# A change to a kernel

A Trainium2 kernel in raw Bass. Each change is traced through the code before it is run; then its result is given, and at the end why.

## The inputs

From the reference program:

~~~python
D_MODEL = 1024
BATCH = 1
SEQ = 1024
DEPTH = 2
DEC_BATCH = 8
DEC_SEQ = 1
PAST_LEN = 2048
PAGE_SIZE = 128
N_A = DEPTH // 2
N_B = DEPTH - N_A
GLA_HEADS = 4
GLA_DK = D_MODEL // 2 // GLA_HEADS
GLA_DV = (3 * D_MODEL // 4) // GLA_HEADS
GLA_QK = GLA_HEADS * GLA_DK
GLA_V = GLA_HEADS * GLA_DV
GLA_RANK = 16
GLA_TAU = 16.0
GLA_CHUNK = 64
HEAD_DIM = 64
DIL_KV_HEADS = 4
DIL_PAIRS = ((128, 1), (512, 4), (2048, 16))
N_GROUPS = len(DIL_PAIRS)
WIN_MAX = max(w for w, _ in DIL_PAIRS)
B_Q = N_GROUPS * DIL_KV_HEADS * HEAD_DIM
B_KV = DIL_KV_HEADS * HEAD_DIM
MEM_TOKENS = 256
MEM_HEADS = 4
MEM_Q = MEM_HEADS * HEAD_DIM
A_SPLITS = [GLA_QK, 2 * GLA_QK, 2 * GLA_QK + GLA_V, 2 * GLA_QK + 2 * GLA_V,
            2 * GLA_QK + 2 * GLA_V + GLA_RANK]
A_IN = 2 * GLA_QK + 2 * GLA_V + GLA_RANK + MEM_Q
A_OUT = GLA_V + MEM_Q
B_IN = B_Q + MEM_Q
B_OUT = B_KV + MEM_Q
D_FF = -(-8 * D_MODEL // (3 * 256)) * 256
ROPE_THETA = 10000.0
EPS = 1e-6
def setup_inputs(seed: int = 0) -> dict:
    key = jax.random.key(seed)
    ks = iter(jax.random.split(key, 32))
    def nrm(shape, scale):
        return jax.random.normal(next(ks), shape, jnp.float32) * scale
    def gain(shape):
        return 1.0 + nrm(shape, 0.05)
    win_rows = min(WIN_MAX, PAST_LEN)
    return {
        "x_prompt": nrm((BATCH, SEQ, D_MODEL), 1.0),
        "x_sample": nrm((DEC_BATCH, DEC_SEQ, D_MODEL), 1.0),
        "state_gla": nrm((N_A, DEC_BATCH, GLA_HEADS, GLA_DK, GLA_DV), 0.5),
        "cache_win_k": nrm((DEC_BATCH, win_rows, DIL_KV_HEADS, HEAD_DIM), 1.0),
        "cache_win_v": nrm((DEC_BATCH, win_rows, DIL_KV_HEADS, HEAD_DIM), 1.0),
        "cache_mem_k": nrm((DEPTH, DEC_BATCH, MEM_TOKENS, MEM_HEADS, HEAD_DIM), 1.0),
        "cache_mem_v": nrm((DEPTH, DEC_BATCH, MEM_TOKENS, MEM_HEADS, HEAD_DIM), 1.0),
        "mem_prompt": nrm((BATCH, MEM_TOKENS, D_MODEL), 1.0),
        "norm1": gain((DEPTH, D_MODEL)),
        "norm2": gain((DEPTH, D_MODEL)),
        "a_w_in": nrm((N_A, D_MODEL, A_IN), D_MODEL ** -0.5),
        "a_w_gate2": nrm((N_A, GLA_RANK, GLA_QK), GLA_RANK ** -0.5),
        "a_b_gate": nrm((N_A, GLA_QK), 0.1),
        "a_g_onorm": gain((N_A, GLA_DV)),
        "a_w_out": nrm((N_A, A_OUT, D_MODEL), A_OUT ** -0.5),
        "kv_norm": gain((D_MODEL,)),
        "w_kv": nrm((D_MODEL, 2 * B_KV), D_MODEL ** -0.5),
        "g_k": gain((HEAD_DIM,)),
        "b_w_in": nrm((N_B, D_MODEL, B_IN), D_MODEL ** -0.5),
        "b_g_q": gain((N_B, HEAD_DIM)),
        "b_w_out": nrm((N_B, B_OUT, D_MODEL), B_OUT ** -0.5),
        "mem_norm": gain((DEPTH, D_MODEL)),
        "w_mem_kv": nrm((DEPTH, D_MODEL, 2 * MEM_Q), D_MODEL ** -0.5),
        "g_mem_q": gain((DEPTH, HEAD_DIM)),
        "g_mem_k": gain((DEPTH, HEAD_DIM)),
        "w_ffn_gu": nrm((DEPTH, D_MODEL, 2 * D_FF), D_MODEL ** -0.5),
        "w_ffn_down": nrm((DEPTH, D_FF, D_MODEL), D_FF ** -0.5),
    }
def setup_inputs(seed=0):
    import zlib
    import numpy as np
    out = dict(_drawn_inputs(seed))
    spreads = {}
    factors = {'b_g_q': 8.0, 'g_mem_q': 8.0}
    for name, (base, spread) in spreads.items():
        noise = np.random.default_rng([zlib.crc32(name.encode()), seed]).standard_normal(out[name].shape)
        drawn = base * np.exp(spread * noise) if base else spread * noise
        out[name] = __import__('jax').numpy.asarray(drawn.astype(out[name].dtype))
    for name, factor in factors.items():
        out[name] = (out[name] * factor).astype(out[name].dtype)
    return out
~~~

## The kernel

This version passes the check below. Parts that the changes do not touch are left out, as marked.

~~~python
from contextlib import ExitStack
import numpy as np
import concourse.bass as bass
from concourse import mybir
F32 = mybir.dt.float32
F32R = mybir.dt.float32r
BF16 = mybir.dt.bfloat16
U8 = mybir.dt.uint8
ACT = mybir.ActivationFunctionType
ALU = mybir.AluOpType
AX = mybir.AxisListType
P = 128
D = 1024
KT = D // P
SEQ, NB = 1024, 8
T = SEQ + NB
CH = T // 3
NCH = 3
MEM = 256
HD = 64
H = 4
DV = 192
NBLK = SEQ // P
FF = 2816
JFF = FF // (2 * P)
EPS = 1e-6
WSLOT = 3
NWIN = 129
GROUPS = ((P, 1), (512, 4), (2048, 16))
A_M, A_R, A_Q, A_K, A_V, A_G = range(0, 2), (2,), range(3, 7), range(7, 11), range(11, 17), range(17, 23)
NA_IN = 23
B_M, B_K, B_Q, B_V = range(0, 2), range(2, 4), range(4, 10), range(10, 12)
NB_IN = 12
NB_NORM = 30
U_MEM = 0
U_AIN = U_MEM + 8
U_AOUT = U_AIN + NA_IN
U_FFA = U_AOUT + KT
U_KV = U_FFA + 6 * JFF
U_BOUT = U_KV + NB_IN
U_FFB = U_BOUT + 4
NUNIT = U_FFB + 6 * JFF
G_N1, G_N2, G_KV, G_MN = 0, 16, 32, 40
G_MQ, G_MK, G_Q, G_K, G_ON, G_BIAS = 56, 58, 60, 61, 62, 64
NG = 68
def chunk(c):
    return slice(c * CH, (c + 1) * CH)
NCST = 776
def steps_of(nt):
    return [(t, c) for c in range(NCH) for t in range(3)] + [(t, c) for t in range(3, nt) for c in range(NCH)]
def tokens_of(view, g, blk):
    if g == 0:
        return view[:, blk * P:(blk + 1) * P]
    if g == 1:
        r, nb = blk % 4, blk // 4
        return view[:, r + 512 * nb:r + 512 * nb + 509:4]
    return view[:, blk:blk + SEQ - 7:8]
def tokens_of4(view, g, b):
    if g == 0:
        return view[:, 512 * b:512 * b + 512].rearrange("p (n m) -> p n m", n=4)
    if g == 1:
        return view[:, 512 * b:512 * b + 512].rearrange("p (m r) -> p r m", r=4)
    return view[:, 0:SEQ].rearrange("p (m c) -> p c m", c=8)[:, 4 * b:4 * b + 4]
def key_blocks(g, blk):
    before = {0: blk - 1 if blk >= 1 else None, 1: blk - 4 if blk >= 4 else None, 2: None}[g]
    return ([(before, True)] if before is not None else []) + [(blk, False)]
W_STEPS = [(0, range(0, 4), 0, False), (0, range(4, 8), 0, False), (0, range(1, 4), 1, True), (0, range(4, 8), 1, True),
           (1, range(0, 4), 0, False), (1, range(4, 8), 0, False), (1, range(4, 8), 4, True),
           (2, range(0, 4), 0, False), (2, range(4, 8), 0, False)]
NW = len(W_STEPS)
def trunk_program(nc, x_d, mem_d, w_d, cst_d, lvl_d, tri_d, gain_d, gate2_d, sel_d, rope_d, state_d,
# ... lines 72 to 74 left out
    with ctx:
        def at(name, shape, offset, dt=F32):
            return nc.alloc_sbuf_tensor_at(name, shape, dt, offset=offset)
        def bank(i):
            return ctx.enter_context(nc.psum_tensor(f"bank{i}", [P, 512], F32))
        def sem(name):
            return ctx.enter_context(nc.semaphore(name))
        ROW = T * 4
        O_W = 16512
# ... lines 84 to 86 left out
        O_X = O_W + 36864
        x_hi = at("x_hi", [P, KT, T], O_X, F32R)
        x_lo = at("x_lo", [P, KT, T], O_X + KT * ROW, F32R)
        O_H = O_X + 2 * KT * ROW
        h = at("h", [P, KT, T], O_H)
        O_C = O_H + KT * ROW
# ... lines 93 to 103 left out
        O_L = O_C + 18144
# ... lines 105 to 119 left out
        gate2 = at("gate2", [16, 512], O_H + 5 * ROW + 3072)
        lvl = at("lvl", [P, 8, P], O_H + 5 * ROW + 9376, U8)
        lvl_raw = at("lvl_raw", [P, 8, P], O_X + 34816)
        q_b = at("q_b", [P, 6, T], O_L)
        mq_b = at("mq_b", [P, 2, T], O_L + 6 * ROW)
# ... lines 125 to 160 left out
        O_G = O_X + 6 * ROW
# ... lines 162 to 180 left out
        g_spill = nc.dram_tensor("g_spill", [P, 6, T], F32, kind="Internal").ap()
        s_wg = sem("w_scaled")
        s_w = [sem(f"w_landed{i}") for i in range(WSLOT)]
        s_whi, s_wlo, s_wused = sem("w_hi_made"), sem("w_split"), sem("w_used")
        s_cst, s_gain, s_lvl_in, s_lvl, s_mem = sem("constants_landed"), sem("gains_landed"), sem("level_masks_landed"), sem("level_masks_cast"), sem("mem_landed")
        s_x = [sem(f"x_landed{c}") for c in range(NCH)]
        s_zero = sem("zero_set")
# ... lines 188 to 228 left out
        HN_MK, HN_MQA = 0, 4
        HEAD_A = ([(mk_raw[:, i // 2, i % 2], G_MK + i // 2, mk_t[:, i // 2, i % 2]) for i in range(4)]
                  + [(mq_a[:, i % 2, chunk(i // 2)], G_MQ, mq_a[:, i % 2, chunk(i // 2)]) for i in range(2 * NCH)])
        STEPS_A, STEPS_B, STEPS_AO = steps_of(NA_IN), steps_of(NB_IN), steps_of(KT)
        MEM_TURN = range(6, 10)
        STEPS_BO = [(t, c) for t in range(KT) for c in range(NCH)]
        def dest_b(t):
            if t in B_M:
                return mq_b[:, t - B_M[0]], G_MQ + 1
            if t in B_K:
                return k_b[:, t - B_K[0]], G_K
            if t in B_Q:
                return q_b[:, t - B_Q[0]], G_Q
            return v_b[:, t - B_V[0]], None
        HEAD_B = [(dest_b(t)[0][:, chunk(c)], dest_b(t)[1], c) for t, c in STEPS_B[:NB_NORM]]
        ROPE_B = [i for i, (t, c) in enumerate(STEPS_B[:NB_NORM]) if t not in B_M]
        HN_B = 10
        MEM_AT = ([12 + 3 * i for i in range(NBLK)], [6 + 3 * i for i in range(NBLK)])
        GATE_STEP = MEM_AT[0][-1] + 7
        MM_AIN = 0
        MM_AOUT = MM_AIN + 2 * NA_IN
        MM_FFA = MM_AOUT + 2 * KT
        MM_FF = 4 * 2 + 23
        MM_KV = MM_FFA + MM_FF * JFF
        MM_BOUT = MM_KV + 2 * NB_IN
        MM_FFB = MM_BOUT + 20
        EV_KV = 8 + 3 * NA_IN
        EV_END = EV_KV + 3 * NB_IN
        NLEV = 7
        MEM_SAMPLES_AT = [(0, 1), (0, 2), (1, 0), (1, 1)]
        def diagonal(blk, src_shape):
            n = src_shape[1]
            return bass.AP(blk[:].tensor, blk[:].offset, [[n * NB * 32, P], [NB * 32, n], [36, NB], [1, 4]])
        NSTEP = NLEV + 2
        TAU = 16.0
        def halves(t2d, s):
            v = t2d.rearrange("p (n h s) -> p n h s", h=2, s=s)
            return v[:, :, 0], v[:, :, 1]
        HK = KT // 2
        def norm_half(n, half):
            return 2 * n + half
        def tile_ready(eng, mm0, u0, t, c):
            if c < NCH - 1:
                eng.wait_ge(s_mm, mm0 + (3 * c + t if t < 3 else 2 * t + c) + 1)
            else:
                eng.wait_ge(s_wused, u0 + t + 1)
        block = ctx.enter_context(nc.Block())
        @block.sync
        def _(sp):
            for s in range(WSLOT):
                sp.dma_start(w_raw[:, s], w_d[s]).then_inc(s_w[s], 16)
            with sp.Fori(1, NUNIT // WSLOT) as g:
                for s in range(WSLOT):
                    sp.wait_ge(s_wlo, WSLOT * g + (s + 1 - WSLOT))
                    sp.dma_start(w_raw[:, s], w_d[bass.ds(WSLOT * g + s, 1)].rearrange("a p n -> p (a n)")).then_inc(s_w[s], 16)
            for u in range(NUNIT // WSLOT * WSLOT, NUNIT):
                sp.wait_ge(s_wlo, u + 1 - WSLOT)
                sp.dma_start(w_raw[:, u % WSLOT], w_d[u]).then_inc(s_w[u % WSLOT], 16)
        @block.gpsimd
        def _(pool):
            def split(s, landed, made, used):
                pool.wait_ge(s_w[s], landed)
                if used is not None:
                    pool.wait_ge(s_wused, used)
                nc.gpsimd.tensor_tensor(w_hi[:, s], w_raw[:, s], zero[:].broadcast_to([P, 1024]), ALU.add).then_inc(s_whi, 1)
                pool.wait_ge(s_whi, made)
                nc.gpsimd.tensor_tensor(w_lo[:, s], w_raw[:, s], w_hi[:, s].bitcast(F32), ALU.subtract).then_inc(s_wlo, 1)
# ... lines 296 to 300 left out
            G_GLA = (U_AOUT + 2) // WSLOT
# ... lines 302 to 345 left out
            def product(out, parts, middle=None):
                n = len(parts)
                for i, (wh, wl, xh, xl) in enumerate(parts):
                    if middle and i == n // 2:
                        pe.wait_ge(*middle)
                    pe.matmul(out, wh, xh, start=(i == 0), stop=False)
                    pe.matmul(out, wh, xl, start=False, stop=False)
                    mm = pe.matmul(out, wl, xh, start=False, stop=(i == n - 1))
                return mm
            def tile_parts(s, cols, nk=KT, base=0, row=0):
                def w(t, k):
                    return t[:, s, base + k * P:base + (k + 1) * P]
                return [(w(w_hi, k), w(w_lo, k), x_hi[:, row + k, cols], x_lo[:, row + k, cols]) for k in range(nk)]
            def norm_sum(n, nk, width):
                pe.wait_ge(s_fold, n + 1)
                if n >= 2:
                    pe.wait_ge(s_ln, n - 1)
                for k in range(nk):
                    src = sq[:, k, 0:width] if nk > 1 else sq[:, (n - 1) % NCH, 0:width]
                    mm = pe.matmul(banks[6 + n % 2][:, 0:width], ones, src, start=(k == 0), stop=(k == nk - 1))
                mm.then_inc(s_sum, 1)
            def head_sum(i, width):
                pe.wait_ge(s_hsq, i + 1)
                if i >= 1:
                    pe.wait_ge(s_hln, i)
                pe.matmul(banks[6][:, 0:width], head_ones, hsq[:, i % 2, 0:width], start=True, stop=True).then_inc(s_hsum, 1)
            def mem_tile(t):
                pe.wait_ge(s_wlo, U_MEM + t + 1)
                if t == 0:
                    pe.wait_ge(s_ml0, 1)
                if t == 4:
                    pe.wait_ge(s_lo, 1)
                if t >= 6:
                    pe.wait_ge(s_ev, t - 5)
                li, c0 = t // 4, T - 2 * MEM
                mm = product(banks[t % 6][:, 0:MEM], tile_parts((U_MEM + t) % WSLOT, slice(c0 + li * MEM, c0 + (li + 1) * MEM)))
                mm.then_inc(s_wused, 1)
# ... lines 383 to 425 left out
            def step_product(u0, ev0, norm, n, t, c):
                if c == 0 or t < 3:
                    pe.wait_ge(s_wlo, u0 + t + 1)
                middle = None
                if n < 9:
                    pe.wait_ge(s_lo, norm_half(norm + c, 0))
                    middle = s_lo, norm_half(norm + c, 1)
                pe.wait_ge(s_ev, ev0 + max(n - 2, 0))
                mm = product(banks[n % 3][:, 0:CH], tile_parts((u0 + t) % WSLOT, chunk(c)), middle)
                mm.then_inc(s_mm if c < NCH - 1 else s_wused, 1)
            def gate_products(hh):
                if hh == 0:
                    pe.wait_ge(s_gate2, 16)
                    pe.wait_ge(s_pok, NBLK)
                    pe.wait_ge(s_ptk, 2 * NBLK)
                elif hh == 1:
                    pe.wait_ge(s_zb, 3)
                else:
                    pe.wait_ge(s_oe, 4 * (hh - 1))
                for c in range(NCH):
                    pe.matmul(banks[(3 if hh == 0 else 4) + c][:, 0:CH], gate2[:, hh * P:(hh + 1) * P], glr[:, chunk(c)],
                              start=True, stop=True).then_inc(s_z, 1)
# ... lines 448 to 477 left out
            def mem_samples(L, part):
                bk = banks[7]
                if part == 0:
                    pe.wait_ge(s_qb, 4 * L + 4)
                    pe.wait_ge(s_cache, 48 * (L + 1))
                    pe.wait_ge(s_vt, 18)
                    for t in range(2):
                        for b in range(NB):
                            mm = pe.matmul(bk[0:32, 0:MEM], q_blk[:, t, b], ck[:, t, b], start=(t + b == 0), stop=(t == 1 and b == NB - 1))
                    mm.then_inc(s_dsc, 1)
                if part == 1:
                    pe.wait_ge(s_dpn, 2 * L + 1)
                    for kt in range(2):
                        mm = pe.transpose(bk[:, MEM + kt * 32:MEM + (kt + 1) * 32], dp[:, kt * P:(kt + 1) * P], ident[0:32, 0:32])
                    mm.then_inc(s_dpt, 1)
                if part == 2:
                    pe.wait_ge(s_dptk, L + 1)
                    for b in range(NB):
                        for kt in range(2):
                            mm = pe.matmul(bk[0:32, 0:MEM], p_blk[:, kt, b], cv[kt][:, b], start=(b + kt == 0), stop=(b == NB - 1 and kt == 1))
                    mm.then_inc(s_dpo, 1)
                if part == 3:
                    pe.wait_ge(s_dpn, 2 * L + 2)
                    for t in range(2):
                        mm = pe.matmul(bk[:, MEM + 64 + t * NB:MEM + 64 + (t + 1) * NB], dp[:, t * P:(t + 1) * P], smp_col, start=True, stop=True)
                    mm.then_inc(s_dpo, 1)
# ... lines 504 to 521 left out
            def state_updates(hh):
                pe.wait_ge(s_kt, 2 * hh + 2)
                pe.wait_ge(s_zb, 3 * min(hh + 2, H))
                pe.wait_ge(s_dpok, 1)
                if hh >= 1:
                    pe.wait_ge(s_oe, 4 * hh)
                for b in range(NBLK):
                    pe.matmul(banks[4 + b // 2][:, (b % 2) * DV:(b % 2 + 1) * DV], k_tok[:, b], v_tok[:, b, hh * DV:(hh + 1) * DV],
                              start=True, stop=True).then_inc(s_kv, 1)
            def outs(hh):
                half = slice(HD * (hh % 2), HD * (hh % 2) + HD)
                pe.wait_ge(s_cp, NBLK * (hh + 1))
                pe.wait_ge(s_st, NBLK * (hh + 1))
                for b in range(NBLK):
                    cols = slice((b % 4) * P, (b % 4 + 1) * P)
                    for e0, e1, out in ((0, P, banks[4 + b // 4][:, cols]), (P, DV, banks[6 + b // 4][half, cols])):
                        mm = pe.matmul(out, v_tok[:, b, hh * DV + e0:hh * DV + e1], s_accs[hh % 2][:, b], start=True, stop=(b == 0))
                        if b >= 1:
                            mm = pe.matmul(out, st[:, b - 1, e0:e1], q_dec[:, b * P:(b + 1) * P], start=False, stop=True)
                mm.then_inc(s_go, 1)
# ... lines 542 to 574 left out
            def sample_updates(hh):
                pe.wait_ge(s_sk1, hh + 1)
                if hh == 0:
                    pe.wait_ge(s_oln, H)
                if hh == 1:
                    pe.wait_ge(s_skk, 1)
                if hh >= 2:
                    pe.wait_ge(s_soe, 2 * (hh - 1))
                for b in range(NB):
                    mm = pe.matmul(banks[4 * (hh % 2) + b // 2][:, (b % 2) * DV:(b % 2 + 1) * DV], k_one[:, hh, b],
                                   vs_a[:, hh * DV:(hh + 1) * DV], start=True, stop=True)
                mm.then_inc(s_su, 1)
            def sample_outs(hh):
                half = slice(HD * (hh % 2), HD * (hh % 2) + HD)
                pe.wait_ge(s_sn, 8 * (hh + 1))
                for b in range(NB):
                    pe.matmul(banks[4 * (hh % 2)][:, b:b + 1], st_smp[:, hh, b, 0:P], q_a[:, hh, SEQ + b:SEQ + b + 1], start=True, stop=True)
                    mm = pe.matmul(banks[4 * (hh % 2) + 1][half, b:b + 1], st_smp[:, hh, b, P:DV], q_a[:, hh, SEQ + b:SEQ + b + 1],
                                   start=True, stop=True)
                mm.then_inc(s_so, 1)
# ... lines 595 to 614 left out
            def after_outs(c):
                pe.wait_ge(s_clo, 2 * (c + 1))
                pe.wait_ge(s_oln, 2 * H)
            def between_outs(n):
                if n == 0:
                    out_sums(2)
                if n == 3:
                    pe.wait_ge(s_oln, H * NCH)
# ... lines 623 to 813 left out
            def after_mix(c):
                if c == 0:
                    pe.wait_ge(s_wok, 2 * H)
                    pe.wait_ge(s_woc, 2 * H)
                pe.wait_ge(s_clo, 2 * NCH + 2 * (c + 1))
# ... lines 819 to 821 left out
        def _(act):
# ... lines 823 to 828 left out
            def rstd_of(bank_, out, scale, log_sem, exp_sem, n):
                nc.scalar.activation(out, bank_, ACT.Ln, scale=scale, bias=EPS).then_inc(log_sem, 1)
                act.wait_ge(log_sem, n + 1)
                nc.scalar.activation(out, out, ACT.Exp, scale=-0.5).then_inc(exp_sem, 1)
            def square(i, n, src, width):
                if n >= 1:
                    act.wait_ge(s_sum, n)
                nc.scalar.activation(sq[:, :, 0:width], src, ACT.Square).then_inc(s_sq, 1)
            def norm_rstd(n, width, out):
                act.wait_ge(s_sum, n + 1)
                if n >= 1:
                    act.wait_ge(s_xt, max(norm_half(n - 2, 1), 1))
                rstd_of(banks[6 + n % 2][:, 0:width], out[:, n % 2, 0:width], 1.0 / D, s_ln, s_rs, n)
            def norm_hi(n, dst):
                for half in range(2):
                    act.wait_ge(s_xt, norm_half(n, half))
                    k = slice(HK * half, HK * (half + 1))
                    nc.scalar.activation(dst[:, k], xt[:, k], ACT.Copy).then_inc(s_hi, 1)
            def head_square(i, src):
                if i >= 2:
                    act.wait_ge(s_hsum, i - 1)
                nc.scalar.activation(hsq[:, i % 2, 0:src.shape[1]], src, ACT.Square).then_inc(s_hsq, 1)
            def head_rstd(i, width):
                act.wait_ge(s_hsum, i + 1)
                if i >= 2:
                    act.wait_ge(s_hn, i - 1)
                rstd_of(banks[6][:, 0:width], rstd[:, i % 2, 0:width], 1.0 / HD, s_hln, s_hrs, i)
# ... lines 856 to 901 left out
            def mem_samples(L, part):
                if part == 0:
                    act.wait_ge(s_dnb, L + 1)
                    nc.scalar.activation(dp[:], banks[7][0:32, 0:MEM], ACT.Exp, scale=HD ** -0.5, bias=dst4[:, 1:2],
                                         accum_out=dst4[:, 2:3]).then_inc(s_dpe, 1)
                if part == 1:
                    act.wait_ge(s_dpt, L + 1)
                    nc.scalar.activation(diagonal(p_blk, [P, 2]), banks[7][:, MEM:MEM + 64].rearrange("p (k b m) -> p k b m", k=2, b=NB), ACT.Copy).then_inc(s_dptk, 1)
# ... lines 910 to 932 left out
            def sample_decay(hh):
                act.wait_ge(s_la, hh + 1)
                nc.scalar.activation(a_smp[:, hh], gate_bufs[hh][0][:, SEQ:T], ACT.Exp, scale=1.0 / TAU).then_inc(s_as, 1)
# ... lines 936 to 980 left out
            act.wait_ge(s_ev, 8 + 3 * NA_IN)
            act.dma_start(lvl_raw[:], lvl_d).then_inc(s_lvl_in, 16)
            act.dma_start(ck[:], cmk_d[0]).then_inc(s_cache, 16)
            for kt in range(2):
                act.dma_start(cv[kt][:], cmv_d[0, :, kt]).then_inc(s_cache, 16)
            def keys_kept(hh):
                act.wait_ge(s_ss, NSTEP * (hh + 1))
                if hh >= 1:
                    act.wait_ge(s_kv, NBLK * hh)
                n = NSTEP * hh + NLEV + 1
                for b in range(2):
                    nc.scalar.activation(k_tok[:, 4 * b:4 * b + 4], banks[2 * (n % 2) + b][:].rearrange("p (j m) -> p j m", j=4), ACT.Copy).then_inc(s_kt, 1)
            def outs_kept(hh):
                half = slice(HD * (hh % 2), HD * (hh % 2) + HD)
                act.wait_ge(s_go, hh + 1)
                for b in range(2):
                    nc.scalar.activation(o_a[:, hh, b * 512:(b + 1) * 512], banks[4 + b][:], ACT.Copy).then_inc(s_oe, 1)
                    nc.scalar.activation(o_a[half, 4 + hh // 2, b * 512:(b + 1) * 512], banks[6 + b][half], ACT.Copy).then_inc(s_oe, 1)
# ... lines 999 to 1033 left out
            def out_norm(c):
                if c >= 1:
                    act.wait_ge(s_osum, H * c)
                nc.scalar.activation(o_sq[:], o_a[:, :, chunk(c)], ACT.Square).then_inc(s_osq, 1)
                if c >= 1:
                    act.wait_ge(s_onm, c)
                for r in range(H):
                    act.wait_ge(s_osum, H * c + r + 1)
                    nc.scalar.activation(o_rs[:, r], banks[r + 4 * (c // 2)][:, 0:CH], ACT.Ln, scale=1.0 / DV, bias=EPS).then_inc(s_oln, 1)
                act.wait_ge(s_oln, H * (c + 1))
                nc.scalar.activation(o_rs[:], o_rs[:], ACT.Exp, scale=-0.5).then_inc(s_ors, 1)
# ... lines 1045 to 1061 left out
            def mix_hi(c):
                act.wait_ge(s_tok, c + 1)
                nc.scalar.activation(x_hi[:, 0:6, chunk(c)], tok_a[:, :, chunk(c)], ACT.Copy).then_inc(s_chi, 1)
                nc.scalar.activation(x_hi[:, 6:8, chunk(c)], mq_a[:, :, chunk(c)], ACT.Copy).then_inc(s_chi, 1)
# ... lines 1066 to 1075 left out
            def residual_squares(L, order):
                for n, (t, c) in enumerate(order):
                    act.wait_ge(s_res, 24 * L + n + 1)
                    a = sum(1 for t0, _ in order[:max(n - 4, 0)] if t0 > 0)
                    if a:
                        act.wait_ge(s_tacc, 18 * L + a)
                    nc.scalar.activation(sq[:, c] if t == 0 else sq[:, 3 + n % 5], h[:, t, chunk(c)], ACT.Square).then_inc(s_tsq, 1)
            residual_squares(0, STEPS_AO)
            def norm_after_residual(norm):
                norm_rstd(norm, CH, rstd)
                norm_rstd(norm + 1, CH, rstd)
                norm_hi(norm, x_hi[:, :, chunk(0)])
                norm_rstd(norm + 2, CH, rstd)
                norm_hi(norm + 1, x_hi[:, :, chunk(1)])
                norm_hi(norm + 2, x_hi[:, :, chunk(2)])
# ... lines 1091 to 1093 left out
                    def at_(base, k):
                        return base if first else k * j + base
# ... lines 1096 to 1113 left out
            def norm_square(c):
                act.wait_ge(s_down, 24 * (JFF - 1) + KT * (c + 1))
                square(SQ_KV + c, NORM_KV + c, h[:, :, chunk(c)], CH)
# ... lines 1117 to 1150 left out
            act.wait_ge(s_dpo, 3)
            act.dma_start(wk[:, :, :, :, 0:P], wink_d).then_inc(s_wc, 16)
            act.dma_start(wv[:], winv_d).then_inc(s_wc, 16)
            act.wait_ge(s_db, 1)
            nc.scalar.activation(pd[:], banks[4][0:32, 0:3 * NWIN].rearrange("p (g m) -> p g m", g=3), ACT.Exp, scale=HD ** -0.5,
                                 bias=wst[:, 1:2], accum_out=wst[:, 2:3]).then_inc(s_de, 1)
            act.wait_ge(s_dpt_, 1)
            nc.scalar.activation(diagonal(pw_blk, [P, 3]), banks[5][:, 0:96].rearrange("p (g b m) -> p g b m", g=3, b=NB), ACT.Copy).then_inc(s_dptk_, 1)
            act.wait_ge(s_do, 2)
            act.dma_start(sel_raw[:], sel_d).then_inc(s_sel_in, 16)
            for i in range(NW * H):
                hh, w = i // NW, i % NW
                act.wait_ge(s_w2, i + 1)
                if i >= 2:
                    act.wait_ge(s_wo, i - 1)
                n = len(W_STEPS[w][1])
                nc.scalar.activation(pw[:, i % 2, 0:n], banks[i % 4][:, 0:n * P].rearrange("p (n m) -> p n m", n=n), ACT.Exp,
                                     scale=HD ** -0.5).then_inc(s_we, 1)
                if w == 1 and hh >= 1 or i == NW * H - 1:
                    done = hh if w == 1 else hh + 1
                    act.wait_ge(s_wo, NW * done)
                    if done >= 2:
                        act.wait_ge(s_wod, NCH * (done - 1))
                    for b in range(2):
                        nc.scalar.activation(o_sb[:, 512 * b:512 * b + 512], banks[4 + b][:], ACT.Copy).then_inc(s_woc, 1)
            for c in range(NCH):
                act.wait_ge(s_wod, NCH * (H - 1) + c + 1)
                nc.scalar.activation(x_hi[:, 0:2, chunk(c)], tok_b[:, :, chunk(c)], ACT.Copy).then_inc(s_chi, 1)
                nc.scalar.activation(x_hi[:, 2:4, chunk(c)], mq_b[:, :, chunk(c)], ACT.Copy).then_inc(s_chi, 1)
            residual_squares(1, STEPS_BO)
            swiglu(1, NORM_B2, U_FFB, MM_FFB)
            for c in range(NCH):
                act.wait_ge(s_down, 48 * JFF - KT * (NCH - 1 - c))
                act.dma_start(y_d[:, :, chunk(c)], h[:, :, chunk(c)]).then_inc(s_out, 16)
            act.wait_ge(s_out, 16 * 7)
        @block.vector
        def _(dve):
            def fold(i, n, width):
                v = sq[:, :, 0:width]
                dve.wait_ge(s_sq, i + 1)
                nc.vector.tensor_tensor(v[:, 0:4], v[:, 0:4], v[:, 4:8], ALU.add).then_inc(s_f1, 1)
                dve.wait_ge(s_f1, i + 1)
                nc.vector.tensor_tensor(v[:, 0:2], v[:, 0:2], v[:, 2:4], ALU.add).then_inc(s_fold, 1)
            def norm_apply(n, src, g0, rs, dst, done=s_xt):
                w = src.shape[2]
                dve.wait_ge(s_rs, n + 1)
                for k in range(KT):
                    op = nc.vector.scalar_tensor_tensor(out=dst[:, k], in0=src[:, k], scalar=gain[:, g0 + k:g0 + k + 1],
                                                        in1=rs[:, n % 2, 0:w], op0=ALU.mult, op1=ALU.mult)
                    if n and k == HK - 1:
                        op.then_inc(done, 1)
                op.then_inc(done, 1)
            def norm_lo(n, dst, hi, src):
                for half in range(2 if n else 1):
                    k = slice(HK * half, HK * (half + 1)) if n else slice(0, KT)
                    dve.wait_ge(s_hi, norm_half(n, half) if n else 1)
                    nc.vector.tensor_tensor(dst[:, k], src[:, k], hi[:, k].bitcast(F32), ALU.subtract).then_inc(s_lo, 1)
            def apply_chunk(n, c, g0, rs):
                if n >= 1:
                    dve.wait_ge(s_lo, norm_half(n - 1, 1))
                norm_apply(n, h[:, :, chunk(c)], g0, rs, xt)
            def lo_chunk(n, c):
                norm_lo(n, x_lo[:, :, chunk(c)], x_hi[:, :, chunk(c)], xt[:])
            def head_apply(i, src, g, dst):
                dve.wait_ge(s_hrs, i + 1)
                nc.vector.scalar_tensor_tensor(out=dst, in0=src, scalar=gain[:, g:g + 1], in1=rstd[:, i % 2, 0:src.shape[1]],
                                               op0=ALU.mult, op1=ALU.mult).then_inc(s_hn, 1)
            dve.wait_ge(s_gain, 16)
            dve.wait_ge(s_mem, 16)
            fold(0, 0, MEM)
            norm_apply(0, mt, G_MN, rstd, mem_xt[:, 0], s_mx0)
            norm_apply(0, mt, G_MN + KT, rstd, mem_xt[:, 1])
            first, second = slice(T - 2 * MEM, T - MEM), slice(T - MEM, T)
            dve.wait_ge(s_mh0, 1)
            nc.vector.tensor_tensor(x_lo[:, :, first], mem_xt[:, 0], x_hi[:, :, first].bitcast(F32), ALU.subtract).then_inc(s_ml0, 1)
            norm_lo(0, x_lo[:, :, second], x_hi[:, :, second], mem_xt[:, 1])
            for c in range(NCH):
                dve.wait_ge(s_x[c], 16)
            fold(SQ_A1, NORM_A1, CH)
            apply_chunk(NORM_A1, 0, G_N1, rstd_b)
            fold(SQ_A1 + 1, NORM_A1 + 1, CH)
            lo_chunk(NORM_A1, 0)
            apply_chunk(NORM_A1 + 1, 1, G_N1, rstd_b)
            fold(SQ_A1 + 2, NORM_A1 + 2, CH)
            lo_chunk(NORM_A1 + 1, 1)
            def mem_attention(L, mq, n):
                if n in MEM_AT[L]:
                    a = NBLK * L + MEM_AT[L].index(n)
                    dve.wait_ge(s_sc, a + 1)
                    if a >= 1:
                        dve.wait_ge(s_pe, a)
                        dve.wait_ge(s_nb, a)
                    for par in range(2):
                        nc.vector.tensor_reduce(nmax[:, 2 * par:2 * par + 2], banks[3 + par][:].rearrange("p (r m) -> p r m", r=2),
                                                AX.X, ALU.max, negate=True).then_inc(s_mx, 1)
                    dve.wait_ge(s_mx, 2 * a + 2)
                    nc.vector.tensor_scalar(nbias, nmax, HD ** -0.5, None, ALU.mult).then_inc(s_nb, 1)
                if n - 1 in MEM_AT[L]:
                    a = NBLK * L + MEM_AT[L].index(n - 1)
                    dve.wait_ge(s_pe, a + 1)
                    if a >= 1:
                        dve.wait_ge(s_pn, a)
                    nc.vector.reciprocal(rsums, psums).then_inc(s_ra, 1)
                    dve.wait_ge(s_ra, a + 1)
                    for j in range(H):
                        op = nc.vector.tensor_scalar(mem_pr[L][:, j], mem_pr[L][:, j], rsums[:, j:j + 1], None, ALU.mult)
                    op.then_inc(s_pn, 1)
                if n - 4 in MEM_AT[L]:
                    i = MEM_AT[L].index(n - 4)
                    dve.wait_ge(s_po, NBLK * L + i + 1)
                    nc.vector.tensor_copy(mq[:, :, i * P:(i + 1) * P], banks[5][:, 0:2 * P].rearrange("p (r m) -> p r m", r=2)).then_inc(s_pok, 1)
            def cumulate(hh):
                z, temp = gate_bufs[hh]
                dve.wait_ge(s_zt, 3 * hh + 3)
                nc.vector.scalar_tensor_tensor(out=z, in0=z, scalar=0.0, in1=temp, op0=ALU.min, op1=ALU.subtract).then_inc(s_la, 1)
                dve.wait_ge(s_la, hh + 1)
                if hh == 1:
                    dve.wait_ge(s_lvl, 1)
                for b in range(NBLK):
                    cols = slice(b * P, (b + 1) * P)
                    nc.vector.tensor_tensor_scan(b_cums[hh % 2][:, cols], ones, z[:, cols], 0.0, ALU.mult, ALU.add).then_inc(s_bc, 1)
            for n in range(3 * NA_IN):
                if 1 <= n <= len(HEAD_A):
                    head_apply(HN_MK + n - 1, *HEAD_A[n - 1])
                if n == 0:
                    apply_chunk(NORM_A1 + 2, 2, G_N1, rstd_b)
                if n == 1:
                    lo_chunk(NORM_A1 + 2, 2)
                if n in MEM_TURN:
                    i = MEM_TURN.index(n)
                    dve.wait_ge(s_mvT, i + 1)
                    nc.vector.tensor_copy(mv_t[:, i // 2, i % 2], banks[3 + i % 2][:, 0:MEM]).then_inc(s_mvt, 1)
                mem_attention(0, mq_a, n)
                if n == GATE_STEP + 4:
                    cumulate(0)
                i, b = divmod(n - 3 * (A_V[0] + 1), 3)
                if 0 <= i < 6:
                    dve.wait_ge(s_vT, 3 * i + b + 1)
                    if b < 2:
                        nc.vector.tensor_copy(v_tok[:, 4 * b:4 * b + 4, i * P:(i + 1) * P], banks[7][:].rearrange("p (j m) -> p j m", j=4)).then_inc(s_vt, 1)
                    else:
                        nc.vector.tensor_copy(vs_a[:, i * P:(i + 1) * P], banks[7][0:NB, 0:P]).then_inc(s_vt, 1)
            def mem_samples(L, mq, used, part):
                sel = (slice(0, HD), slice(HD, P))
                if part == 0:
                    dve.wait_ge(s_wused, used)
                    nc.vector.memset(q_blk[:], 0.0).then_inc(s_qz, 1)
                    nc.vector.memset(p_blk[:], 0.0).then_inc(s_qz, 1)
                    dve.wait_ge(s_qz, 2 * L + 2)
                    for t in range(2):
                        for par in range(2):
                            diag = bass.AP(q_blk[sel[par], t].tensor, q_blk[sel[par], t].offset + 2 * t + par, [[2 * NB * 32, HD], [36, NB]])
                            nc.vector.tensor_copy(diag, mq[sel[par], t, SEQ:T]).then_inc(s_qb, 1)
                if part == 1:
                    dve.wait_ge(s_dsc, L + 1)
                    nc.vector.tensor_reduce(dst4[:, 0:1], banks[7][0:32, 0:MEM], AX.X, ALU.max, negate=True).then_inc(s_dmx, 1)
                    dve.wait_ge(s_dmx, L + 1)
                    nc.vector.tensor_scalar(dst4[:, 1:2], dst4[:, 0:1], HD ** -0.5, None, ALU.mult).then_inc(s_dnb, 1)
                if part == 2:
                    dve.wait_ge(s_dpe, L + 1)
                    nc.vector.reciprocal(dst4[:, 3:4], dst4[:, 2:3]).then_inc(s_dra, 1)
                    dve.wait_ge(s_dra, L + 1)
                    nc.vector.tensor_scalar(dp[:], dp[:], dst4[:, 3:4], None, ALU.mult).then_inc(s_dpn, 1)
                if part == 3:
                    dve.wait_ge(s_dpo, 2 * L + 1)
                    nc.vector.tensor_tensor(dp[:], banks[7][0:32, 0:MEM], smp_head.rearrange("p t m -> p (t m)"), ALU.mult).then_inc(s_dpn, 1)
                if part == 4:
                    dve.wait_ge(s_dpo, 2 * L + 2)
                    nc.vector.tensor_copy(mq[:, :, SEQ:T], banks[7][:, MEM + 64:MEM + 80].rearrange("p (t b) -> p t b", t=2)).then_inc(s_dpok, 1)
            dve.wait_ge(s_lvl_in, 16)
            nc.vector.tensor_copy(lvl[:], lvl_raw[:]).then_inc(s_lvl, 1)
            dve.wait_ge(s_wused, U_AIN + NA_IN)
            for hh in range(2):
                nc.vector.memset(s_accs[hh][:], 0.0).then_inc(s_sz, 1)
            def decayed(hh, l):
                n = NSTEP * hh + l
                dve.wait_ge(s_ex, n + 1)
                if l == NLEV:
                    dve.wait_ge(*((s_go, hh) if hh >= 1 else (s_dpo, 1)))
                    nc.vector.tensor_tensor(q_dec[:], q_a[:, hh, 0:SEQ], dec[:, n % 2], ALU.mult).then_inc(s_mu, 1)
                    return
                if n >= 2:
                    dve.wait_ge(s_ss, n - 1)
                if l == NLEV + 1:
                    nc.vector.tensor_tensor(dqk[:, n % 2], k_a[:, hh, 0:SEQ], dec[:, n % 2], ALU.mult).then_inc(s_mu, 1)
                    return
                s = 2 ** l
                elo, ehi = halves(dec[:, n % 2], s)
                xlo, xhi = halves(dqk[:, n % 2], s)
                nc.vector.tensor_tensor(xlo, halves(k_a[:, hh, 0:SEQ], s)[0], elo, ALU.mult)
                nc.vector.tensor_tensor(xhi, halves(q_a[:, hh, 0:SEQ], s)[1], ehi, ALU.mult).then_inc(s_mu, 1)
            def keep(hh, l):
                n = NSTEP * hh + l
                dve.wait_ge(s_ss, n + 1)
                if l == 0 and hh >= 2:
                    dve.wait_ge(s_go, hh - 1)
                if l == 0:
                    dve.wait_ge(s_sz, 2)
                    dve.wait_ge(s_lvl, 1)
                if NBLK * hh + l >= 1:
                    dve.wait_ge(s_cp, NBLK * hh + l)
                if l < NLEV:
                    s = 2 ** l
                    for b in range(2):
                        into = s_accs[hh % 2][:, 4 * b:4 * b + 4].rearrange("p b (n h s) -> p b n h s", h=2, s=s)[:, :, :, 1]
                        mask = halves(lvl[:, l], s)[1].unsqueeze(1).broadcast_to(list(into.shape))
                        scores = banks[2 * (n % 2) + b][:].rearrange("p (b n h s) -> p b n h s", b=4, h=2, s=s)[:, :, :, 1]
                        op = nc.vector.copy_predicated(into, mask, scores)
                    op.then_inc(s_cp, 1)
                    return
                for b in range(2):
                    op = nc.vector.copy_predicated(s_accs[hh % 2][:, 4 * b:4 * b + 4], lvl[:, l:l + 1].broadcast_to([P, 4, P]),
                                                   banks[2 * (n % 2) + b][:].rearrange("p (j m) -> p j m", j=4))
                op.then_inc(s_cp, 1)
            def states(hh):
                for b in range(NBLK):
                    dve.wait_ge(s_kv, NBLK * hh + 2 * (b // 2) + 2)
                    up = banks[4 + b // 2][:, (b % 2) * DV:(b % 2 + 1) * DV]
                    if b == 0:
                        if hh >= 1:
                            dve.wait_ge(s_gst, 16 * hh)
                            dve.wait_ge(s_go, hh)
                        nc.vector.tensor_copy(st[:, 0], up).then_inc(s_st, 1)
                        dve.wait_ge(s_be, hh + 1)
                    else:
                        dve.wait_ge(s_st, NBLK * hh + b)
                        nc.vector.scalar_tensor_tensor(out=st[:, b], in0=st[:, b - 1], scalar=b_end[:, b:b + 1], in1=up,
                                                       op0=ALU.mult, op1=ALU.add).then_inc(s_st, 1)
            mem_samples(0, mq_a, U_AIN + NA_IN, 0)
            for hh in range(H):
                for l in range(NSTEP):
                    decayed(hh, l)
                    if l == 6 and hh + 1 < H:
                        cumulate(hh + 1)
                    if hh == 0 and l in (3, 4, 7, 8):
                        mem_samples(0, mq_a, U_AIN + NA_IN, {3: 1, 4: 2, 7: 3, 8: 4}[l])
                    if 1 <= l:
                        keep(hh, l - 1)
                    if l == 1 and hh >= 1:
                        states(hh - 1)
            states(H - 1)
            def out_apply(c):
                dve.wait_ge(s_ors, c + 1)
                for r in range(H):
                    nc.vector.scalar_tensor_tensor(out=o_a[:, r, chunk(c)], in0=o_a[:, r, chunk(c)], scalar=gain[:, G_ON:G_ON + 1],
                                                   in1=o_rs[:, r], op0=ALU.mult, op1=ALU.mult)
                for r in range(H):
                    half = slice(HD * (r % 2), HD * (r % 2) + HD)
                    x = o_a[half, 4 + r // 2, chunk(c)]
                    op = nc.vector.scalar_tensor_tensor(out=x, in0=x, scalar=gain[half, G_ON + 1:G_ON + 2],
                                                        in1=o_rs[half, r], op0=ALU.mult, op1=ALU.mult)
                op.then_inc(s_onm, 1)
            dve.wait_ge(s_skt, 1)
            nc.vector.tensor_copy(k_smp[:], banks[4][0:NB, :].rearrange("p (h m) -> p h m", h=H)).then_inc(s_skk, 1)
            dve.wait_ge(s_skk, 1)
            dve.wait_ge(s_go, H)
            dve.wait_ge(s_gst, 16 * H)
            for hh in range(H):
                nc.vector.tensor_tensor(k_one[:, hh], k_smp[:, hh:hh + 1].broadcast_to([NB, NB, P]),
                                        ident[0:NB, 0:NB].unsqueeze(2).broadcast_to([NB, NB, P]), ALU.mult).then_inc(s_sk1, 1)
            out_apply(0)
            dve.wait_ge(s_sin, 16)
            dve.wait_ge(s_as, H)
            for hh in range(H):
                dve.wait_ge(s_su, hh + 1)
                for b in range(NB):
                    nc.vector.scalar_tensor_tensor(out=st_smp[:, hh, b], in0=st_smp[:, hh, b], scalar=a_smp[:, hh, b:b + 1],
                                                   in1=banks[4 * (hh % 2) + b // 2][:, (b % 2) * DV:(b % 2 + 1) * DV],
                                                   op0=ALU.mult, op1=ALU.add).then_inc(s_sn, 1)
            dve.wait_ge(s_gsil, 1)
            for c in range(NCH + 1):
                if 1 <= c < NCH:
                    out_apply(c)
                if c < NCH:
                    dve.wait_ge(s_onm, c + 1)
                    nc.vector.tensor_tensor(tok_a[:, :, chunk(c)], o_a[:, :, chunk(c)], g_a[:, :, chunk(c)], ALU.mult).then_inc(s_tok, 1)
                if c < 1:
                    continue
                c -= 1
                dve.wait_ge(s_chi, 2 * c + 2)
                nc.vector.tensor_tensor(x_lo[:, 0:6, chunk(c)], tok_a[:, :, chunk(c)], x_hi[:, 0:6, chunk(c)].bitcast(F32), ALU.subtract).then_inc(s_clo, 1)
                nc.vector.tensor_tensor(x_lo[:, 6:8, chunk(c)], mq_a[:, :, chunk(c)], x_hi[:, 6:8, chunk(c)].bitcast(F32), ALU.subtract).then_inc(s_clo, 1)
            def add_residual(order, mm0, u0, per_unit, n0):
                L = n0 // 24
                mm = a = 0
                for n in range(len(order) + 2):
                    if n < len(order):
                        t, c = order[n]
                        if c < NCH - 1 or t % per_unit < per_unit - 1:
                            mm += 1
                            dve.wait_ge(s_mm, mm0 + mm)
                        else:
                            dve.wait_ge(s_wused, u0 + t // per_unit + 1)
                        nc.vector.tensor_tensor(h[:, t, chunk(c)], h[:, t, chunk(c)], banks[n % 6][:, 0:CH], ALU.add).then_inc(s_res, 1)
                    m = n - 2
                    if m >= 0 and order[m][0] > 0:
                        acc = sq[:, order[m][1]]
                        dve.wait_ge(s_tsq, n0 + m + 1)
                        if a >= 1:
                            dve.wait_ge(s_tacc, 18 * L + min(a, 18))
                        nc.vector.tensor_tensor(acc, acc, sq[:, 3 + m % 5], ALU.add).then_inc(s_tacc if a < 18 else s_fold, 1)
                        a += 1
            dve.wait_ge(s_h, 32)
            add_residual(STEPS_AO, MM_AOUT, U_AOUT, 1, 0)
            def swiglu(L, norm, g0, u0, mm0, last_norm):
                for c in range(NCH):
                    apply_chunk(norm + c, c, g0, rstd)
                    lo_chunk(norm + c, c)
                def step(j, first=False, last=False):
                    def at_(base, k):
                        return base if first else k * j + base
                    for f in range(2):
                        for c in range(NCH + 1):
                            if c < NCH:
                                i = 6 * JFF * L + 3 * f + c
                                dve.wait_ge(s_sil, at_(i + 1, 6))
                                if c < NCH - 1:
                                    dve.wait_ge(s_mm, at_(mm0 + (2 * c + 2 if first and f == 0 else 4 * f + 2 + c + 1), MM_FF))
                                else:
                                    dve.wait_ge(s_wused, at_(u0 + 2 * f + 2, 6))
                                if i >= 3 or not first:
                                    dve.wait_ge(s_hlo, at_(i - 2, 6))
                                nc.vector.tensor_tensor(hid[:, c], sil[:, c], banks[3 + c][:, 0:CH], ALU.mult).then_inc(s_hid, 1)
                            if c >= 1:
                                i = 6 * JFF * L + 3 * f + c - 1
                                dve.wait_ge(s_hhi, at_(i + 1, 6))
                                nc.vector.tensor_tensor(hid_lo[:, f, chunk(c - 1)], hid[:, c - 1], hid_hi[:, f, chunk(c - 1)].bitcast(F32),
                                                        ALU.subtract).then_inc(s_hlo, 1)
                    for c in range(NCH):
                        for m in range(KT):
                            n = KT * c + m
                            if n < 23:
                                dve.wait_ge(s_mm, at_(mm0 + 8 + n + 1, MM_FF))
                            else:
                                dve.wait_ge(s_wused, at_(u0 + 6, 6))
                            i = 24 * JFF * L + n
                            if not first:
                                dve.wait_ge(s_down, at_(i - 23, 24))
                            nc.vector.tensor_tensor(h[:, m, chunk(c)], h[:, m, chunk(c)], banks[n % 6][:, 0:CH], ALU.add).then_inc(s_down, 1)
                            if last:
                                last_norm(n)
                step(0, first=True)
                with dve.Fori(1, JFF - 1) as j:
                    step(j)
                step(JFF - 1, last=True)
            def wide_apply(n, c):
                dve.wait_ge(s_lo, norm_half(n - 1, 1))
                dve.wait_ge(s_rs, n + 1)
                for half in range(2):
                    k = slice(HK * half, HK * (half + 1))
                    nc.vector.tensor_tensor(xt[:, k], h[:, k, chunk(c)], rstd_b[:, n % 2:n % 2 + 1].broadcast_to([P, HK, CH]), ALU.mult).then_inc(s_xt, 1)
            def norm_in_last_step(n):
                if n == KT + 3:
                    fold(SQ_KV, NORM_KV, CH)
                if n == 2 * KT + 1:
                    wide_apply(NORM_KV, 0)
                if n == 2 * KT + 5:
                    fold(SQ_KV + 1, NORM_KV + 1, CH)
# ... lines 1509 to 1536 left out
            def maxima(pair):
                i = 20 * pair
                for g in range(3):
                    per = 4 if g == 2 else 2
                    for b in range(NBLK // per):
                        for hh in (2 * pair, 2 * pair + 1):
                            dve.wait_ge(s_w1, i + 1)
                            nc.vector.tensor_reduce(m_col[:, g, hh, per * b:per * (b + 1)], banks[i % 4][:].rearrange("p (n m) -> p n m", n=per),
                                                    AX.X, ALU.max).then_inc(s_m1, 1)
                            i += 1
                    if (pair, g) in MEM_SAMPLES_AT:
                        mem_samples(1, mq_b, U_KV + NB_IN, 1 + MEM_SAMPLES_AT.index((pair, g)))
# ... lines 1549 to 1604 left out
            def mix_split(c):
                dve.wait_ge(s_chi, 2 * NCH + 2 * c + 2)
                nc.vector.tensor_tensor(x_lo[:, 0:2, chunk(c)], tok_b[:, :, chunk(c)], x_hi[:, 0:2, chunk(c)].bitcast(F32), ALU.subtract).then_inc(s_clo, 1)
                nc.vector.tensor_tensor(x_lo[:, 2:4, chunk(c)], mq_b[:, :, chunk(c)], x_hi[:, 2:4, chunk(c)].bitcast(F32), ALU.subtract).then_inc(s_clo, 1)
# ... lines 1609 to 1630 left out
_OUTS = [("y", (P, KT, T)), ("gstate", (H, P, DV)), ("sstate", (H, P, NB, DV)), ("kwin", (P, 2, T)), ("vwin", (P, 2, T)),
         ("mk", (P, 2, 2, MEM)), ("mv", (P, 2, 2, MEM))]
_E_ORDER = np.concatenate([np.arange(hh * DV, hh * DV + P) for hh in range(H)]
                          + [np.arange(hh * DV + P, (hh + 1) * DV) for hh in range(H)])
def _constants():
# ... lines 1636 to 1642 left out
    cst = np.concatenate([ident, np.ones((P, P)), head, swap, smp, smp_head], axis=1).astype(np.float32)
    lvl = []
    for s in (1, 2, 4, 8, 16, 32, 64):
        same = (i[:, None] // (2 * s)) == (i[None, :] // (2 * s))
        lvl.append(same & (i[:, None] % (2 * s) < s) & (i[None, :] % (2 * s) >= s))
    lvl.append(np.eye(P, dtype=bool))
    lvl = np.stack(lvl, 1).astype(np.float32)
    ge = i[None, :] >= i[:, None]
    no = -1e30
# ... lines 1652 to 1655 left out
    for hh in range(H):
# ... lines 1657 to 1662 left out
    rope = np.stack([np.concatenate([cos] * 4), np.concatenate([-sin, sin] * 2)], 1).astype(np.float32)
    return cst, lvl, tri, sel, rope
def _tiles(w):
    k, n = w.shape
    if n % P:
        w = np.concatenate([w, np.zeros((k, P - n % P), w.dtype)], 1)
    return w.reshape(KT, P, -1, P).transpose(2, 1, 0, 3).reshape(-1, P, KT * P)
def _ffn_units(gu, down):
    g, u = _tiles(gu[:, :FF]), _tiles(gu[:, FF:])
    d = down.reshape(FF // P, P, D)
    order = [x for j in range(JFF) for x in (g[2 * j], u[2 * j], g[2 * j + 1], u[2 * j + 1], d[2 * j], d[2 * j + 1])]
    return np.stack(order)
def _rows(a):
    return a.T.reshape(-1, P, a.shape[0]).transpose(1, 0, 2)
def kernel(x_prompt, x_sample, state_gla, cache_win_k, cache_win_v, cache_mem_k, cache_mem_v, mem_prompt,
# ... lines 1678 to 1683 left out
    (x_prompt, x_sample, state_gla, cache_win_k, cache_win_v, cache_mem_k, cache_mem_v, mem_prompt,
     norm1, norm2, a_w_in, a_w_gate2, a_b_gate, a_g_onorm, a_w_out, kv_norm, w_kv, g_k, b_w_in, b_g_q,
     b_w_out, mem_norm, w_mem_kv, g_mem_q, g_mem_k, w_ffn_gu, w_ffn_down) = map(a, (
         x_prompt, x_sample, state_gla, cache_win_k, cache_win_v, cache_mem_k, cache_mem_v, mem_prompt,
         norm1, norm2, a_w_in, a_w_gate2, a_b_gate, a_g_onorm, a_w_out, kv_norm, w_kv, g_k, b_w_in, b_g_q,
         b_w_out, mem_norm, w_mem_kv, g_mem_q, g_mem_k, w_ffn_gu, w_ffn_down))
    cst, lvl, tri, sel, rope = _constants()
    x = _rows(np.concatenate([x_prompt[0], x_sample[:, 0]], 0))
    w = a_w_in[0]
# ... lines 1693 to 1702 left out
    two = lambda v: np.tile(v, 2)[:, None]
# ... lines 1704 to 1711 left out
    wv = np.stack([cache_win_v[:, ix] for ix in rows]).reshape(3, NB, P, 256).transpose(2, 0, 1, 3)
    arrays = dict(x=x, mem=_rows(mem_prompt[0]), w=weights, cst=cst, lvl=lvl, tri=tri, gain=gains, gate2=a_w_gate2[0],
                  sel=sel, rope=rope, state=state_gla[0].transpose(1, 2, 0, 3), cmk=ck, cmv=cv, wink=wk, winv=wv)
    arrays = {f"in_{n}": f(v) for n, v in arrays.items()}
    nc = bacc.Bacc("TRN2", target_bir_lowering=False, num_devices=1)
    args = [nc.dram_tensor(n, v.shape, mybir.dt.from_np(v.dtype), kind="ExternalInput").ap() for n, v in arrays.items()]
    args += [nc.dram_tensor(f"out_{n}", s, F32, kind="ExternalOutput").ap() for n, s in _OUTS]
# ... lines 1719 to 1730 left out
~~~

## The check

Each version is built for the chip and then run in the instruction-level simulator with its race detector on. The run must end, and the outputs must be finite and agree with the reference within bounds. A version can fail by a data race, a semaphore race, a deadlock, NaN or inf, wrong values, a read of memory that it has not written, or a refusal by the build. The simulator fills memory that was never written with NaN and refuses most reads of bytes that still belong to an earlier tile.

## Change 1, to the kernel above

~~~diff
--- before.py
+++ after.py
@@ -1264,8 +1264,6 @@
                 dve.wait_ge(s_zt, 3 * hh + 3)
                 nc.vector.scalar_tensor_tensor(out=z, in0=z, scalar=0.0, in1=temp, op0=ALU.min, op1=ALU.subtract).then_inc(s_la, 1)
                 dve.wait_ge(s_la, hh + 1)
-                if hh == 1:
-                    dve.wait_ge(s_lvl, 1)
                 for b in range(NBLK):
                     cols = slice(b * P, (b + 1) * P)
                     nc.vector.tensor_tensor_scan(b_cums[hh % 2][:, cols], ones, z[:, cols], 0.0, ALU.mult, ALU.add).then_inc(s_bc, 1)
@@ -1317,8 +1315,6 @@
                 if part == 4:
                     dve.wait_ge(s_dpo, 2 * L + 2)
                     nc.vector.tensor_copy(mq[:, :, SEQ:T], banks[7][:, MEM + 64:MEM + 80].rearrange("p (t b) -> p t b", t=2)).then_inc(s_dpok, 1)
-            dve.wait_ge(s_lvl_in, 16)
-            nc.vector.tensor_copy(lvl[:], lvl_raw[:]).then_inc(s_lvl, 1)
             dve.wait_ge(s_wused, U_AIN + NA_IN)
             for hh in range(2):
                 nc.vector.memset(s_accs[hh][:], 0.0).then_inc(s_sz, 1)
@@ -1377,6 +1373,9 @@
                         nc.vector.scalar_tensor_tensor(out=st[:, b], in0=st[:, b - 1], scalar=b_end[:, b:b + 1], in1=up,
                                                        op0=ALU.mult, op1=ALU.add).then_inc(s_st, 1)
             mem_samples(0, mq_a, U_AIN + NA_IN, 0)
+            dve.wait_ge(s_lvl_in, 16)
+            nc.vector.tensor_copy(lvl[:], lvl_raw[:]).then_inc(s_lvl, 1)
+            dve.wait_ge(s_lvl, 1)
             for hh in range(H):
                 for l in range(NSTEP):
                     decayed(hh, l)
~~~

### Trace

1. Hunks in order.
 - Hunk 1 drops `if hh == 1: dve.wait_ge(s_lvl, 1)` from `cumulate`; it touches `s_lvl` and `b_cums[1]`.
 - Hunk 2 drops the wait on `s_lvl_in` and the cast `lvl_raw` to `lvl` from their place ahead of the `s_accs` memsets.
 - Hunk 3 puts wait, cast and a new `dve.wait_ge(s_lvl, 1)` after `mem_samples(0, ..., 0)` and before the head loop.

2. Operands of the moved cast. `lvl_raw` is [128, 8, 128] float32, 4096 bytes at O_X + 34816, up to O_X + 38912. A ROW is 1032 * 4 = 4128 bytes, so `x_lo` starts at O_X + 33024 and the mask load lies inside it. `lvl` is 1024 bytes of uint8 at O_H + 30016, inside `h` (33024 bytes). The instruction itself is unchanged, and legal for VectorE in SBUF.

3. Does every reader of `lvl` still follow the cast? The printed reader is `keep`. `keep(0, 0)` is called at hh=0, l=1, after the new cast, and itself waits `s_lvl` 1. The later levels and hh=3 follow on the same queue. The cast completes before the head loop starts because of the new wait.

4. Removed wait in `cumulate`. Calls: `cumulate(0)` at n = GATE_STEP + 4 = 33 + 7 + 4 = 44 of the 69-step loop, where the old condition was false; `cumulate(1)` at hh=0, l=6; then `cumulate(2)` and `cumulate(3)`. What did the wait guard? It stood ahead of the scan writing `b_cums[1]`; whether that scan reaches mask bytes is in left-out lines. All calls with hh >= 1 now come after `dve.wait_ge(s_lvl, 1)` on the same queue, so the cast has finished reading. The removed wait is dominated.

5. Can the delay make a cycle? `s_lvl` now needs `s_wused` >= U_AIN + NA_IN, `s_qz` >= 2 and `s_lvl_in` 16. `s_qz` comes from VectorE's own two memsets. `s_lvl_in` comes from the ScalarE DMA after `s_ev` >= 8 + 69 = 77, that is, after every input projection has been evicted, which needs all 23 units multiplied. So `s_wused` was already due without the cast. A hidden ScalarE or TensorE wait on `s_lvl` would only be delayed; part 0 waits on nothing from after that point. No cycle appears.

6. Now the instructions that were overtaken: two `s_accs` memsets, the `q_blk` and `p_blk` memsets, four diagonal copies. Could one write into `lvl_raw` before the cast reads it, or while the DMA lands? Their addresses are left out. In the old order they followed the cast with no wait on `s_lvl`; their only waits were `s_wused` and `s_qz`. The kernel elsewhere puts a semaphore on same-engine overwrites (`apply_chunk` waits `s_lo`). An overlap would have been an unguarded overwrite there, so the printed lines point to disjoint bytes, without proving it.

7. Dropping `s_lvl_in` ahead of these also drops the implied `s_ev` >= 77. Do the memsets need it? `s_wused` says TensorE has finished reading `x_hi` and `x_lo`, but the last ScalarE evictions may still run. Those carry the `A_G` tiles; where they stage is in left-out lines. The second use, `mem_samples(1, mq_b, U_KV + NB_IN, ...)`, takes the same form of `s_wused` wait for `q_blk` and `p_blk`. The `s_accs` bytes against that staging remain unproven.

8. Are the copies from `mq[..., SEQ:T]` ready? `HEAD_A` has 4 + 6 = 10 entries, applied at n = 1..10. Memory attention starts at n = 12, and its results return through `s_po` at n = 16 up to n = 37, with columns up to 1024. The sample columns 1024..1031 were written by head steps 8 and 9, long before n = 68. The TensorE waits that consume them are partly hidden, but the old `s_ev` wait concerned evictions; the head outputs come from VectorE.

9. TensorE may see `s_qb` 4 sooner. Part 0 also waits `s_cache` 48, whose DMAs are issued after the same `s_ev` 77 wait, and `s_vt` 18, so bank 7 has been read out by VectorE. Starting earlier brings no new bank 7 access there.

10. Semaphore counts: `s_lvl` still rises once, `s_sz` to 2, and in `mem_samples(0, ..., 0)` `s_qz` to 2 and `s_qb` to 4. All have VectorE as sole incrementer, so no threshold changes meaning. Other engines writing mask bytes through a hidden wait on `s_lvl` remain covered; one leaning on `s_sz` or `s_qb` instead would not be, and no printed line shows one.

11. Weighing: no fault follows from the printed lines. The riskiest access is the `s_accs` memset running before ScalarE's last evictions; its printed guard is `dve.wait_ge(s_wused, U_AIN + NA_IN)`. The overwrite of the mask load is closed by `dve.wait_ge(s_lvl, 1)` before the head loop. The forecast is a pass, with a data race as the remaining risk.

Verdict before the run: it passes the check (chance of passing: 77 in 100).

### Result

The version passed the check.

## Why change 1 passed

A near version read memory that it had not written, or went out of bounds:

~~~text
RuntimeError: Attempt to read data for sbuf tensor lvl_raw_79 (id: 36) accessed memory that's potentially conflicting with
  - dqk_120 (line 77, 
~~~

From that version to this one:

~~~diff
--- before.py
+++ after.py
@@ -1265,6 +1265,4 @@
                 nc.vector.scalar_tensor_tensor(out=z, in0=z, scalar=0.0, in1=temp, op0=ALU.min, op1=ALU.subtract).then_inc(s_la, 1)
                 dve.wait_ge(s_la, hh + 1)
-                if hh == 1:
-                    dve.wait_ge(s_lvl, 1)
                 for b in range(NBLK):
                     cols = slice(b * P, (b + 1) * P)
@@ -1376,10 +1374,10 @@
                                                        op0=ALU.mult, op1=ALU.add).then_inc(s_st, 1)
             mem_samples(0, mq_a, U_AIN + NA_IN, 0)
+            dve.wait_ge(s_lvl_in, 16)
+            nc.vector.tensor_copy(lvl[:], lvl_raw[:]).then_inc(s_lvl, 1)
+            dve.wait_ge(s_lvl, 1)
             for hh in range(H):
                 for l in range(NSTEP):
                     decayed(hh, l)
-                    if hh == 0 and l == 0:
-                        dve.wait_ge(s_lvl_in, 16)
-                        nc.vector.tensor_copy(lvl[:], lvl_raw[:]).then_inc(s_lvl, 1)
                     if l == 6 and hh + 1 < H:
                         cumulate(hh + 1)
~~~

Hunk 2 decides it. The easiest break is `dqk`: the near version's message says a read of `lvl_raw` met bytes potentially conflicting with `dqk`. There `decayed(0, 0)` came first and wrote both halves of `dqk[:, 0]` through `xlo` and `xhi`; only then, under `if hh == 0 and l == 0:`, did `tensor_copy(lvl[:], lvl_raw[:])` read the mask load. The `s_lvl_in` wait proves that the DMA landed, not that nobody overwrote it since.

This version reads `lvl_raw` before the head loop, and `dve.wait_ge(s_lvl, 1)` holds the first `dqk` write until the cast has finished. The deciding rule, last read of the old bytes before first write of the new tile, comes from the message and the check. On the wait, the Trainium skill warns that the Vector pipeline flush is not a data-visibility fence; its measurements are of reads after writes. This pair is a write after a read, so whether the wait could be dropped is not run.

The same wait precedes every `cumulate(hh)` with hh >= 1, so the deleted conditional wait is covered. The overtaken memsets and diagonal copies have unprinted addresses; the run reported no conflict for them in the simulator.

On a chip. No chip run of this version is shown, and a pass in the simulator leaves that open.

The trace in hindsight. The forecast was right. Steps 3, 4 and 11 decided it: the cast and its wait stand before the head loop, which is what keeps the mask bytes whole. The trace never names `dqk`, the tile that reuses `lvl_raw`, and ranks the `s_accs` memset as the riskiest access instead. Step 6 rested on unprinted addresses and took the missing `s_lvl` wait in the old order as a hint of disjoint bytes. Step 7 left the `s_accs` bytes against the last evictions open. The pass settles both doubts for the simulator only.

To carry over. When a cast out of a staging buffer moves later on its queue, list each tile first written between the old and new place and just after it, and check that the read completes before any tile that shares the staging bytes is written.
